# A change to a kernel

A Trainium2 kernel in Tile. Each change is traced through the code before it is run; then its result is given, and at the end why.

## The inputs

From the reference program:

~~~python
D_MODEL = 1024
BATCH = 1
SEQ = 2048
DEPTH = 1
GRID_W = 64
CTX_LEN = 256
N_MIXERS = 3
MIX_SHORTCONV = 0
MIX_HYENA = 1
MIX_ATTN = 2
CONV_W = 3
EPS = 1e-6
HY_ORDER = 2
HY_EMB = 33
HY_BANDS = (HY_EMB - 1) // 2
HY_FILTER_HIDDEN = 64
HY_FAST_DECAY = 0.3
HY_SLOW_DECAY = 1.5
HY_TARGET = 1e-2
HEAD_DIM = 128
N_Q_HEADS = D_MODEL // HEAD_DIM
N_KV_HEADS = 2
Q_PER_KV = N_Q_HEADS // N_KV_HEADS
AXIS_DIM = HEAD_DIM // 2
ROPE_THETA = 10000.0
Q_BLOCK = 128
N_EXPERTS = 16
EC_CAPACITY_FACTOR = 2
D_EXPERT = D_MODEL
kernel_name = "hybrid_conv_hyena_gqa_ec_moe_dit"
_drawn_inputs = setup_inputs
def setup_inputs(seed: int = 0) -> dict:
    key = jax.random.key(seed)
    ks = iter(jax.random.split(key, 40))
    D, F = D_MODEL, D_EXPERT
    nA, nB, nC = (len(_layers_of(k)) for k in range(N_MIXERS))
    QKV = (N_Q_HEADS + 2 * N_KV_HEADS) * HEAD_DIM
    def nrm(shape, s):
        return jax.random.normal(next(ks), shape, jnp.float32) * s
    return {
        "x": nrm((BATCH, SEQ, D), 1.0),
        "c": nrm((BATCH, D), 1.0),
        "ctx": nrm((BATCH, CTX_LEN, D), 1.0),
        "c_ctx": nrm((D,), 1.0),
        "ada_w": nrm((DEPTH, D, 6 * D), 0.5 * D ** -0.5),
        "ada_b": nrm((DEPTH, 6 * D), 0.01),
        "norm_g": 1.0 + nrm((DEPTH, 2, D), 0.02),
        "sc_w_in": nrm((nA, D, 3 * D), D ** -0.5),
        "sc_conv": nrm((nA, CONV_W, D), CONV_W ** -0.5),
        "sc_w_out": nrm((nA, D, D), D ** -0.5),
        "hy_w_in": nrm((nB, D, (HY_ORDER + 1) * D), D ** -0.5),
        "hy_conv": nrm((nB, CONV_W, (HY_ORDER + 1) * D), CONV_W ** -0.5),
        "hy_f_w1": nrm((nB, HY_EMB, HY_FILTER_HIDDEN), HY_EMB ** -0.5),
        "hy_f_b1": nrm((nB, HY_FILTER_HIDDEN), 0.02),
        "hy_f_w2": nrm((nB, HY_FILTER_HIDDEN, HY_FILTER_HIDDEN), HY_FILTER_HIDDEN ** -0.5),
        "hy_f_b2": nrm((nB, HY_FILTER_HIDDEN), 0.02),
        "hy_f_w3": nrm((nB, HY_FILTER_HIDDEN, 2 * HY_ORDER * D), HY_FILTER_HIDDEN ** -0.5),
        "hy_sin_freq": 1.0 + nrm((nB, HY_FILTER_HIDDEN), 0.02),
        "hy_skip": nrm((nB, HY_ORDER, D), 1.0),
        "hy_w_out": nrm((nB, D, D), D ** -0.5),
        "at_w_qkv": nrm((nC, D, QKV), D ** -0.5),
        "at_q_g": 1.0 + nrm((nC, HEAD_DIM), 0.02),
        "at_k_g": 1.0 + nrm((nC, HEAD_DIM), 0.02),
        "at_w_o": nrm((nC, N_Q_HEADS * HEAD_DIM, D), (N_Q_HEADS * HEAD_DIM) ** -0.5),
        "moe_router": nrm((DEPTH, D, N_EXPERTS), D ** -0.5),
        "moe_w_gate": nrm((DEPTH, N_EXPERTS, D, F), D ** -0.5),
        "moe_w_up": nrm((DEPTH, N_EXPERTS, D, F), D ** -0.5),
        "moe_w_down": nrm((DEPTH, N_EXPERTS, F, D), F ** -0.5),
    }
def setup_inputs(seed=0):
    import zlib
    import numpy as np
    out = dict(_drawn_inputs(seed))
    spreads = {}
    factors = {'ada_b': 3.664, 'norm_g': 4.03}
    for name, (base, spread) in spreads.items():
        noise = np.random.default_rng([zlib.crc32(name.encode()), seed]).standard_normal(out[name].shape)
        drawn = base * np.exp(spread * noise) if base else spread * noise
        out[name] = jnp.asarray(drawn.astype(out[name].dtype))
    for name, factor in factors.items():
        out[name] = (out[name] * factor).astype(out[name].dtype)
    return out
~~~

## The kernel

This version passes the check below. Parts that the changes do not touch are left out, as marked.

~~~python
from contextlib import ExitStack
import concourse.bass as bass
import concourse.tile as tile
from concourse import mybir
from concourse._compat import with_exitstack
F32 = mybir.dt.float32
F32R = mybir.dt.float32r
BF = mybir.dt.bfloat16
I32 = mybir.dt.int32
U16 = mybir.dt.uint16
AF = mybir.ActivationFunctionType
ALU = mybir.AluOpType
AX = mybir.AxisListType
PSUM = bass.MemoryType.PSUM
P = 128
D = 1024
L = 2048
E = 16
CAP = 256
KD = D // P
NB = L // P
# ... lines 22 to 33 left out
N_GROUP = 7
AHEAD = 4
def dram(src, offset, ap):
    return bass.AP(tensor=src.tensor, offset=src.offset + offset, ap=ap)
@with_exitstack
def block_kernel(ctx: ExitStack, tc, x, c, ada_w, ada_b, norm_g, w_in, conv, w_out, router, wg, wu, wd, out):
    nc = tc.nc
    ctx.enter_context(tc.manual_schedule())
    consts = ctx.enter_context(tc.tile_pool(name="consts", bufs=1))
# ... lines 43 to 45 left out
    small = ctx.enter_context(tc.tile_pool(name="small", bufs=2))
    n_raw, n_split = 3, 8
    vscr = tc.dram_tile([P, KD, L], F32, name="vscr")
    hscr = tc.dram_tile([L, D], F32, name="hscr")
    hhalf = tc.dram_tile([L, 2, D], U16, name="hhalf")
    fscr = tc.dram_tile([N_GROUP, KD // 2, P, QT], F32, name="fscr")
    rows = tc.dram_tile([3, D], F32, name="rows")
# ... lines 53 to 61 left out
    def row_cols(name, parts, eng=nc.sync):
# ... lines 63 to 65 left out
        for src, offset, n in parts:
            eng.dma_start(t[r:r + n], dram(src, offset, [[P, n], [1, P]]))
# ... lines 68 to 78 left out
    nc.vector.tensor_scalar(s_col, s_col, 1.0, None, op0=ALU.add)
# ... lines 80 to 83 left out
    g2b = consts.tile([P, D], F32, name="g2b")
# ... lines 85 to 93 left out
    def constants(scratch):
        before = consts.tile([P, P], BF, name="before")
        nc.vector.tensor_scalar(before, jp, 0.0, None, op0=ALU.is_gt)
# ... lines 97 to 112 left out
        same, _ = group_of("same", 3, E - 1, [[1, E], [0, 8]])
# ... lines 114 to 118 left out
        mult = consts.tile([P, 5], F32, name="mult")
        nc.gpsimd.iota(mult, pattern=[[4, 5]], base=1, channel_multiplier=0, allow_small_or_imprecise_dtypes=True)
        nc.vector.tensor_scalar(mult, mult, repf, None, op0=ALU.add)
        stepq = consts.tile([P, N_FEW[0] + N_FEW[1], 3], F32, name="stepq")
        biasq = consts.tile([P, N_FEW[0] + N_FEW[1], 2], F32, name="biasq")
        for i in range(N_FEW[0] + N_FEW[1]):
# ... lines 125 to 128 left out
            nc.gpsimd.tensor_scalar(biasq[:, i], mult[:, 3:5], -st, 0.5 * unit, op0=ALU.mult, op1=ALU.add)
# ... lines 130 to 139 left out
            nc.gpsimd.memset(step[:, i:i + 1], st)
            for j in range(2):
                nc.gpsimd.memset(bias[:, i, j:j + 1], 0.5 * (float(1 << LOW) if i < N_HI else 1.0) - (j + 2) * st)
        need = consts.tile([P, 3], F32, name="need")
        nc.gpsimd.memset(need[:, 0:1], float(CAP))
        nc.gpsimd.memset(need[:, 1:3], float(2 * CAP - L))
        zero1 = consts.tile([P, 4], F32, name="zero1")
        nc.gpsimd.memset(zero1, 0.0)
        cnts = [consts.tile([P, 4], F32R, name=f"cnt{i}") for i in range(2)]
        zero1 = zero1[:, 0:1]
        aux = consts.tile([P, E, NB, 5], BF, name="aux")
        nc.gpsimd.iota(aux[:, :, :, 0], pattern=[[0, E], [0, NB]], base=0, channel_multiplier=1,
                       allow_small_or_imprecise_dtypes=True)
        nc.gpsimd.iota(aux[:, :, :, 1], pattern=[[0, E], [1, NB]], base=0, channel_multiplier=0,
                       allow_small_or_imprecise_dtypes=True)
        quick = sameq, rep, stepq, biasq, needq
        return before, ones_b, tri, slot_r, step, bias, need, zero1, cnts, aux, same, quick
    pieces, n_load, n_high, n_done = [], 6, 6, 6
    ws_of = {}
# ... lines 159 to 167 stand in the diff
        if more and more[1] % (n_raw + 2) < 2:
            t = more[0].tile([P] + shape, F32, name="raw", tag="raw", bufs=2)
        else:
            t = wpool.tile([P] + shape, F32, name="raw", tag="raw", bufs=n_raw)
        if more:
            more[1] += 1
# ... lines 174 to 179 stand in the diff
            load_piece(n_load)
            n_load += 1
    def split_high(i):
        nonlocal n_high
        while n_high <= min(i, len(pieces) - 1):
            load_to(n_high)
            t = wpool.tile([P, 2] + pieces[n_high][3], F32R, name="ws", tag="ws", bufs=n_split)
            nc.scalar.activation(t[:, 0], raws[n_high], AF.Copy)
            ws_of[n_high] = t
            n_high += 1
    def split_low(i, eng=None, part=0, n=1):
        nonlocal n_done
        split_high(i)
        t, raw = ws_of[i], raws[i]
        w = pieces[i][3][-1] // n
        s = slice(part * w, (part + 1) * w)
# ... lines 196 to 201 stand in the diff
        while n_done <= min(i, len(pieces) - 1):
            split_low(n_done, eng)
    r_of_last = []
# ... lines 205 to 211 stand in the diff
    w_o = [add_piece(w_out, k * P * D, [[D, P], [1, D]], [D]) for k in range(KD)]
    w_moe = {}
    def add_moe(m, e, h):
        for kk in range(KD // 2):
            for mm_ in (m if isinstance(m, tuple) else (m,)):
                w_moe[mm_, e, h, kk] = add_piece((wg, wu, wd)[mm_], (e * D + 2 * kk * P) * D + h * QT,
                                                 [[D, P], [P * D, 2], [1, QT]], [2, QT])
    for e in range(E + 1):
        for h in range(2):
            if e < E:
                add_moe((0, 1), e, h)
            if e:
                add_moe(2, e - 1, h)
    def rstd_of(src, junk, eng=None):
        ss = small.tile([P, 2], F32, name="ss", tag="ss", bufs=4)
        if eng:
            eng.scalar_tensor_tensor(junk, src, 1.0, src, op0=ALU.mult, op1=ALU.mult, accum_out=ss[:, 0:1])
        else:
            nc.scalar.activation(junk, src, AF.Square, accum_out=ss[:, 0:1])
        nc.gpsimd.tensor_scalar(ss[:, 1:2], ss[:, 0:1], 1.0 / D, EPS, op0=ALU.mult, op1=ALU.add)
# ... lines 232 to 234 left out
    def keys_of(tile_, pS, low):
        n = pS.shape[1]
# ... lines 237 to 243 left out
    def small_tile(name, bufs=2, n=1, dt=F32):
# ... lines 245 to 251 left out
    def search_few(scratch, keys, work):
        sameq, rep, stepq, biasq, needq = quick
        n = keys.shape[2]
        found = []
        for part in range(2):
            key = keys[:, 0]
            if part:
                nc.vector.scalar_tensor_tensor(key, key, found[0], keys[:, 1], op0=ALU.add, op1=ALU.add)
# ... lines 260 to 262 left out
            for i in range(N_FEW[part]):
# ... lines 264 to 266 left out
                for j in (3, 4, 0, 1, 2):
                    hit = scratch(j, n)
                    if j < 3:
                        nc.vector.scalar_tensor_tensor(hit, key, neg, stepq[:, it, j:j + 1].to_broadcast([P, n]),
                                                       op0=ALU.add, op1=ALU.is_ge, accum_out=cnt[:, j:j + 1])
# ... lines 272 to 281 left out
                if not last:
                    nbase = small_tile("nbase", n=2)
                    nc.vector.tensor_scalar(nbase, biasq[:, it + 1], neg, None, op0=ALU.add)
# ... lines 285 to 287 left out
                if not last:
                    nb = small_tile("nb", n=2)
                    nc.vector.scalar_tensor_tensor(nb, hd[:, 20:21].to_broadcast([P, 2]), -st, nbase, op0=ALU.mult,
                                                   op1=ALU.add)
                nn = small_tile("neg", 4)
                nc.vector.tensor_scalar(nn, hd[:, 20:21], -st, neg, op0=ALU.mult, op1=ALU.add)
                neg = nn
            found.append(neg)
# ... lines 296 to 302 left out
    with tc.tile_pool(name="mix", bufs=1) as mix, ExitStack() as ctx_mixd:
        def b4(name, shape=[P, D]):
            return mix.tile(shape, F32, name=name, tag="b4", bufs=4)
        def hl_tile(shape, dt=F32R, name="hl"):
            return mix.tile(shape, dt, name=name, tag="hl", bufs=18)
        def big_tile(shape, dt=F32R, name="ws"):
            return wpool.tile(shape, dt, name=name, tag="ws", bufs=n_split)
        chan = ExitStack()
        cvp = chan.enter_context(tc.tile_pool(name="chan", bufs=1))
        def wide(name, shape=[P, 2 * QT + 4], dt=F32):
            return cvp.tile(shape, dt, name=name, tag="wide", bufs=6)
        def m2(name, n=QT, dt=F32):
            return wide(name, [P, n], dt)
        def junk_tile():
            return m2("junk", D, BF)
        carry = mix.tile([P, KD, 3], F32, name="carry")
        mix.tile([P, 24], F32, name="mixpad")
        nc.gpsimd.memset(carry, 0.0)
        hl, xq = {}, {}
        def load_x(q, b0=0, b1=4):
            xq.setdefault(q, [])
            pair_ = None
            for b in range(b0, b1):
                if q == 1:
                    pair_ = big_tile([P, 2, D], F32, "xt") if b % 2 == 0 else pair_
                    t = pair_[:, b % 2]
                else:
                    t = b4("xt")
                nc.sync.dma_start(t, x[0, q * QT + b * P:q * QT + (b + 1) * P, :])
                xq[q].append(t)
        def norm_x(q, b, eng=None, r=None):
            t = xq[q][b]
            r = r or rstd_of(t, junk_tile())
            if eng is nc.scalar:
# ... lines 337 to 344 left out
        def scale_x(q, k):
            pt, full = pt_hl.pop((q, k)), m2("full")
            t = hl[q, k] = hl_tile([P, 2, QT])
# ... lines 348 to 357 left out
        def load_ada_cols(g):
            k0, n = groups[g]
            ada_t[g] = []
            for r in range(0, KD, 2):
                t = hl_tile([P, 2, 2, n * P], F32)
                ada_t[g].append(t)
                for j in range(2):
                    nc.sync.dma_start(t[:, j], dram(ada_w, (r + j) * P * 6 * D + k0 * P,
                                                    [[6 * D, P], [D, 2], [1, n * P]]))
        def ada_row(g, r):
            return ada_t[g][r // 2][:, r % 2].rearrange("p h c -> p (h c)")
        def ada_cols(g, r0, r1):
            for r in range(r0, r1):
# ... lines 371 to 376 left out
                else:
                    nc.vector.scalar_tensor_tensor(ada_a[g], ada_row(g, r), s_col[:, r:r + 1], ada_a[g],
                                                   op0=ALU.mult, op1=ALU.add)
            if r1 == KD:
                ada_t.pop(g)
# ... lines 382 to 391 left out
        def ada_sum(g):
            ada_mm(g, ada_a.pop(g), ones_f[:, 0:1])
        def ada_fix(g, j):
# ... lines 395 to 398 left out
            if j == groups[g][1] - 1:
                pcols.pop(g)
# ... lines 401 to 408 left out
        def in_out(ps, q, ct):
# ... lines 410 to 414 left out
            u = m2("u", QT + 3)
            nc.gpsimd.tensor_copy(u[:, 0:2], carry[:, ct, 0:2])
            nc.vector.tensor_mul(u[:, 2:2 + QT], cs, pv)
            if last:
                nc.gpsimd.memset(u[:, QT + 2:QT + 3], 0.0)
            y = m2("y", QT + 1)
            nc.scalar.activation(y[:, 0:n], u[:, 1:1 + n], AF.Copy, scale=cw[1][:, ct:ct + 1])
            nc.vector.scalar_tensor_tensor(y[:, 0:n], u[:, 0:n], cw[0][:, ct:ct + 1], y[:, 0:n],
                                           op0=ALU.mult, op1=ALU.add)
            nc.vector.scalar_tensor_tensor(y[:, 0:n], u[:, 2:2 + n], cw[2][:, ct:ct + 1], y[:, 0:n],
                                           op0=ALU.mult, op1=ALU.add)
            nc.vector.tensor_mul(y[:, 1:n], y[:, 1:n], pb[:, 0:n - 1])
            t0 = q * QT
            if q:
                nc.gpsimd.tensor_mul(y[:, 0:1], y[:, 0:1], carry[:, ct, 2:3])
                nc.gpsimd.dma_start(vscr[:, ct, t0 - 1:t0 - 1 + n], y[:, 0:n])
            else:
                nc.gpsimd.dma_start(vscr[:, ct, 0:n - 1], y[:, 1:n])
# ... lines 433 to 449 stand in the diff
                nc.vector.tensor_scalar(ada_acc[g], t, s_col[:, 0:1], None, op0=ALU.mult)
            else:
                nc.vector.scalar_tensor_tensor(ada_acc[g], t, s_col[:, k:k + 1], ada_acc[g], op0=ALU.mult, op1=ALU.add)
            if k == 0:
                bcast_load(dst, ada_b, g * D)
        def ada_end(g, dst):
            for h in range(2):
                pt = tp.tile([P, QT], F32, name="pt", tag="tp")
# ... lines 458 to 466 stand in the diff
            return [mm.tile([P, QT], F32, name="pm", tag="mm") for _ in range(3)]
        w_pair, w_raw = {}, {}
        def W_chan(ps_, ct):
            if ps_ == 0 and ct < 2:
                return lambda k, m: tuple(w_pair[m, k // 4][:, j, k % 4, ct * P:(ct + 1) * P] for j in range(2))
            return lambda k, m: tuple(ws_of[w_chan[ps_, ct, m]][:, j, k] for j in range(2))
        def load_w(g):
            for m in range(3):
                if g == 0:
                    w_raw[m, 0] = wpool.tile([P, 4, 2 * P], F32, name="raw", tag="raw", bufs=n_raw)
                elif g == 2:
                    w_raw[m, 1] = hl_tile([P, 4, 2 * P], F32)
                nc.sync.dma_start(w_raw[m, g // 2][:, 2 * (g % 2):2 * (g % 2) + 2],
                                  dram(w_in, 2 * g * P * 3 * D + m * D, [[3 * D, P], [3 * D * P, 2], [1, 2 * P]]))
        def part_w(g, m):
            return w_pair[m, g // 2], w_raw[m, g // 2], slice(2 * (g % 2), 2 * (g % 2) + 2)
        def high_w(g, ms=range(3)):
            for m in ms:
# ... lines 485 to 502 left out
        vrow, nr = row_cols("v_row", [(ada_b, 0, 16), (norm_g, 0, 8), (conv, 0, 24)], nc.gpsimd)
        rs = [rstd_of(xq[0][b], junk_tile(), nc.vector if b % 2 else None) for b in range(3)]
        norm_x(0, 0, nc.scalar, rs[0])
        rs.append(rstd_of(xq[0][3], junk_tile(), nc.vector))
# ... lines 507 to 513 left out
        nc.vector.scalar_tensor_tensor(A0, bsc_col, 1.0, g0_col, op0=ALU.add, op1=ALU.mult)
# ... lines 515 to 548 left out
            else:
                rs = [rstd_of(xq[1][b], junk_tile()) for b in range(4)]
                for b in range(4):
                    norm_x(1, b, None, rs[b])
            mm_pair(0, k + 1)
            if g < 2:
                load_ada_cols(g + 2)
                load_w(g + 2)
            if g == 1:
                load_x(1)
            if more_g:
                ada_sum(g + 1)
                low_w(g + 1, 0)
            else:
                in_out(pair[0], 0, 0)
                to_hl(1, 0)
            mm_pair(1, k + 1)
        to_hl(1, 1)
        to_hl(1, 2)
# ... lines 568 to 573 stand in the diff
        def full_x(q, k, dst):
            pt = pt_hl.pop((q, k))
            nc.scalar.activation(dst, pt, AF.Identity, scale=A1[:, k:k + 1], bias=sh1[:, k:k + 1])
        def save_full(q, j):
            t = hl_tile([P, 2, QT], F32, "fx")
            for h in range(2):
                turn_x(q, j + 4 * h)
                full_x(q, j + 4 * h, t[:, h])
            for h in range(2):
                nc.gpsimd.dma_start(fscr[group_of_k[q, h], j], t[:, h])
        def load_other(j):
            rows_F[j] = hl_tile([P, 2, QT], F32, "fy")
            for h in range(2):
                nc.sync.dma_start(rows_F[j][:, h], fscr[(B11, B21)[h], j])
        def save_sums(j):
            lo = rows_F.pop(j)
            hi = hl_tile([P, 2, QT], F32, "fx")
            for h in range(2):
                turn_x(3, j + 4 * h)
                full_x(3, j + 4 * h, hi[:, h])
            nc.gpsimd.dma_start(fscr[B22, j], hi[:, 1])
            t = wide("tsum", [P, 2, QT])
            nc.vector.tensor_sub(t[:, 0], hi[:, 0], lo[:, 0])
            nc.gpsimd.dma_start(fscr[T1, j], t[:, 0])
            nc.vector.tensor_sub(t[:, 1], hi[:, 1], t[:, 0])
            nc.gpsimd.dma_start(fscr[T2, j], t[:, 1])
            nc.vector.tensor_sub(hi[:, 0], hi[:, 1], hi[:, 0])
            nc.gpsimd.dma_start(fscr[T3, j], hi[:, 0])
# ... lines 602 to 613 stand in the diff
                for j in range(2):
                    grp[g, 2 * i + j] = t[:, j]
                return
            for j in range(2):
# ... lines 618 to 623 stand in the diff
        def piece_done(i):
            nonlocal n_high, n_done
# ... lines 626 to 632 stand in the diff
            t = blk[n] = hl_tile([P, 2, KD // 2, P], name="sb")
            p, h = ((b, 1), (a, 0), (b, 1), (b, 1), (a, 1), (a, 0), (b, 0))[i]
            full = raw_half(p, h)
            if i == 2:
                nc.vector.tensor_add(full, raw_half(b, 0), full)
            elif i == 3:
                nc.vector.tensor_sub(full, full, raw_half(a, 0))
            elif i == 5:
                nc.vector.tensor_sub(full, full, raw_half(b, 0))
                nc.vector.tensor_sub(raw_half(b, 0), raw_half(a, 1), raw_half(b, 1))
            nc.scalar.activation(t[:, 0], full, AF.Copy)
            nc.vector.tensor_sub(t[:, 1], full, t[:, 0].bitcast(F32))
            if i > 4:
                piece_done(p)
        def product(o, n, first):
            t, g = blk.pop(n), n % N_GROUP
            for j in range(KD // 2):
                r = grp[g, j]
                last = j == KD // 2 - 1
# ... lines 652 to 658 stand in the diff
            o = v[:, 2:2 + 2 * QT]
            nc.vector.tensor_mul(o, c[:, 2:2 + 2 * QT], o)
            nc.gpsimd.tensor_copy(v[:, 0:2], carry[:, ct, 0:2])
            nc.gpsimd.memset(v[:, 2 * QT + 2:2 * QT + 3], 0.0)
            n = 2 * QT + 1
            nc.scalar.activation(c[:, 0:n], v[:, 1:1 + n], AF.Copy, scale=cw[1][:, ct:ct + 1])
        def conv_rest(ct, c, v):
            n = 2 * QT + 1
            nc.vector.scalar_tensor_tensor(c[:, 0:n], v[:, 0:n], cw[0][:, ct:ct + 1], c[:, 0:n],
# ... lines 668 to 676 stand in the diff
            n = N_GROUP * u + i
            if i in (0, 1, 2, 4):
                st[i] = mm.tile([P, QT], F32, name="pm", tag="mm")
            o = st[(0, 1, 2, 1, 4, 1, 2)[i]]
            product(o, n, i in (0, 1, 2, 4))
            if i == 1:
                st["x"] = wide("cx")
            if i == 2:
                st["y"] = wide("cy")
            x, y = st.get("x"), st.get("y")
            q0, q1 = slice(2, 2 + QT), slice(2 + QT, 2 + 2 * QT)
            if i in (1, 2, 3, 5):
                dst = {1: (x, q0), 2: (y, q1), 3: (x, q1), 5: (y, q0)}[i]
                nc.scalar.activation(dst[0][:, dst[1]], o, AF.Copy)
            elif i == 4:
                nc.vector.tensor_add(x[:, q0], x[:, q0], o)
            elif i == 6:
                nc.vector.tensor_add(y[:, q1], y[:, q1], y[:, q0])
                nc.vector.tensor_add(y[:, q0], y[:, q0], st[0])
# ... lines 696 to 722 stand in the diff
                load_x(2 if i == x_step else 3)
            last_i = len(steps) - 1
            ps = new_banks()
            for k in range(KD):
                in_mm(ps, q, W_chan(0, ct), k)
                if (ct, q) == (0, 1) and k + 3 < KD:
                    to_hl(1, k + 3)
                if i in (x_step, x_step + 3) and k in (2, 3, 4, 5):
                    norm_x(2 if i == x_step else 3, k - 2)
                if i == x_step + 1 and k % 2 == 1:
                    save_full(2, k // 2)
                if i == x_step + 3 and k == 7:
                    load_other(0)
                if i in (x_step + 4, x_step + 5) and k in (1, 5):
                    j = 2 * (i - x_step - 4) + k // 4
# ... lines 738 to 753 stand in the diff
                nc.sync.dma_start(rt, dram(router, 0, [[E, P], [E * P, KD], [1, E]]))
# ... lines 755 to 770 stand in the diff
            vb_of[tb] = hl_tile([P, KD, P], F32)
            nc.sync.dma_start(vb_of[tb], vscr[:, :, tb * P:(tb + 1) * P])
        def out_split(tb):
            vb = vb_of.pop(tb)
            vh = hl_tile([P, KD, P])
            vl = hl_tile([P, KD, P])
            nc.scalar.activation(vh, vb, AF.Copy)
# ... lines 778 to 783 stand in the diff
                st = {}
            if n + AHEAD < n_steps:
# ... lines 786 to 816 stand in the diff
        chan.close()
        mixd = ctx_mixd.enter_context(tc.tile_pool(name="mixd", bufs=1, reuse_waits="tile"))
        def m2(name, n=QT, dt=F32):
            return mixd.tile([P, n], dt, name=name, tag="m2", bufs=5)
        def b4(name, shape=[P, D]):
            if name == "xt":
                return mixd.tile(shape, F32, name=name, tag="xt", bufs=3)
            return hl_tile(shape, F32, name)
        junk = mixd.tile([P, D], BF, name="junk")
        xt_of, u_of, ps_of, pl_of, hT_, ex_of, ss_of, r_of, pt_of = ({} for _ in range(9))
        def half(h):
            return slice(h * QT, (h + 1) * QT)
        def out_load_x(tb):
            xt_of[tb] = b4("xt")
            nc.sync.dma_start(xt_of[tb], x[0, tb * P:(tb + 1) * P, :])
        def out_mm(tb, k, hs=(0, 1)):
            ps = ps_of.setdefault(tb, {})
            vh, vl = vs_of[tb]
            w = ws_of[w_o[k]]
# ... lines 836 to 842 left out
        def out_res(tb, h, soon=None):
            if h == 0:
                u_of[tb] = b4("u")
                ss_of[tb] = small.tile([P, 4], F32, name="ss", tag="ss", bufs=4)
            xt, u, ss, s = xt_of[tb], u_of[tb], ss_of[tb], half(h)
            if soon:
# ... lines 849 to 852 left out
                nc.vector.tensor_mul(gA, ps_of[tb][h], g1b[:, s])
# ... lines 854 to 856 left out
            nc.vector.tensor_mul(u[:, s], ps_of[tb][h], g1b[:, s])
            nc.vector.tensor_add(xt[:, s], u[:, s], xt[:, s])
            nc.scalar.activation(junk[:, s], xt[:, s], AF.Square, accum_out=ss[:, h:h + 1])
            nc.vector.tensor_mul(u[:, s], xt[:, s], A2b[:, s])
        def out_rms(tb):
            ss = ss_of.pop(tb)
            nc.gpsimd.tensor_add(ss[:, 2:3], ss[:, 0:1], ss[:, 1:2])
            nc.gpsimd.tensor_scalar(ss[:, 3:4], ss[:, 2:3], 1.0 / D, EPS, op0=ALU.mult, op1=ALU.add)
# ... lines 865 to 871 left out
        def halves_out(tb, u, hs=slice(0, 2)):
            if hs.start == 0:
                uh_of[tb] = hl_tile([P, 2, D], U16)
            uh = uh_of[tb]
            nc.scalar.activation(uh[:, hs], u.bitcast(U16).rearrange("p (d h) -> p h d", h=2)[:, hs], AF.Copy)
            if hs.stop == 2:
                nc.sync.dma_start(hhalf[tb * P:(tb + 1) * P], uh)
                if tb < N_DMA:
                    tr_of[tb] = hl_tile([P, 2 * KD, P], U16)
                    nc.sync.dma_start_transpose(tr_of[tb], uh.rearrange("p h d -> p (h d)"))
        tr_of = {}
        def router_join(tb):
            tr = tr_of.pop(tb).rearrange("p (h k) t -> p h (k t)", h=2)
            full = hl_tile([P, KD, P], F32)
# ... lines 886 to 888 left out
            hi, lo = hT_[tb] = hl_tile([P, KD, P]), hl_tile([P, KD, P])
# ... lines 890 to 895 left out
        def out_h2(tb):
            xt, u = xt_of.pop(tb), u_of.pop(tb)
            for s in (half(0), half(1)):
                nc.vector.scalar_tensor_tensor(u[:, s], u[:, s], r_of[tb][0], sh2b[:, s], op0=ALU.mult, op1=ALU.add)
# ... lines 900 to 902 left out
        def router_t_high(tb, g):
            u = u_of[tb]
            if g == 0:
                hT_[tb] = hl_tile([P, KD, P]), hl_tile([P, KD, P])
# ... lines 907 to 910 left out
        def router_t_low(tb, g):
            s = slice(4 * g, 4 * g + 4)
            nc.vector.tensor_sub(hT_[tb][1][:, s], pt_of.pop((tb, g)), hT_[tb][0][:, s].bitcast(F32))
# ... lines 914 to 932 left out
        def router_four(b0):
# ... lines 934 to 943 left out
            nc.vector.tensor_reduce(sm[:, 4:8], ex, axis=AX.X, op=ALU.add)
# ... lines 945 to 958 left out
        def router_sm(tb):
            pl = pl_of.pop(tb)
            sm = small.tile([P, 3], F32, name="sm", tag="sm", bufs=4)
            lg = small.tile([P, E], F32, name="lg", tag="lg", bufs=2)
            r = r_of.pop(tb)[1]
# ... lines 964 to 976 left out
        def router_gate(tb):
            a, ex = affh[:, tb // 8, :, tb % 8], ex_of.pop(tb)
# ... lines 979 to 983 left out
        def shift_logits():
            st = b4("st")
            for g in range(2):
                pt = tp.tile([P, 4, P], F32, name="pt", tag="tp")
                for j in range(4):
                    nc.tensor.transpose(pt[:, j], sh2b[:, (4 * g + j) * P:(4 * g + j + 1) * P], identf)
# ... lines 990 to 1011 left out
                router_sm(tb - 2)
                router_gate(tb - 2)
            if k in (4, 5) and tb >= N_DMA:
                router_t(tb, k - 4)
            joins = k == 5 and 1 <= tb < N_DMA + 1
            if k == 5 and tb + 2 < NB:
                out_split(tb + 2)
            if joins:
                parts = router_join(tb - 1)
            if k == 5:
                out_h2(tb)
            if joins:
                router_low(tb - 1, parts)
            if k == 7:
                if tb >= N_DMA:
                    router_mm(tb)
                halves_out(tb, u_last[0])
        for tb in range(NB - 1):
            if tb + 2 < NB:
# ... lines 1031 to 1036 stand in the diff
                elif k == 3:
                    shift_logits()
                elif k == 5:
                    out_split(1)
        tb = NB - 1
        out_load_x(tb)
        for k in range(KD):
            out_mm(tb, k, (0,))
            behind(tb - 1, k)
        for k in range(KD):
            out_mm(tb, k, (1,))
            if k == 0:
                out_res(tb, 0)
                router_sum(tb - 1)
                router_sm(tb - 1)
                router_gate(tb - 1)
            if k == 4:
                gA, xA = m2("gA"), m2("xA")
                nc.vector.tensor_mul(gA, g1b[:, half(1)], A2b[:, half(1)])
                nc.vector.tensor_mul(xA, xt_of[tb][:, half(1)], A2b[:, half(1)])
# ... lines 1057 to 1069 left out
        def spare(it):
            if it < 4:
                s = slice(it * CAP, (it + 1) * CAP)
                nc.vector.scalar_tensor_tensor(u[:, s], u[:, s], r, sh2b[:, s], op0=ALU.mult, op1=ALU.add)
# ... lines 1074 to 1084 left out
    def search(key, base, unit, n):
        neg, nb = zero1, bias[:, base]
        for i in range(n):
            st = unit * 4.0 ** (n - 1 - i)
            cnt = cnts[i % 2]
            for j in range(3):
                hit = route.tile([P, CAP], BF, name="hit", tag="hit", bufs=3)
                if j == 0:
                    nc.vector.scalar_tensor_tensor(hit, key, neg, step[:, base + i:base + i + 1].to_broadcast([P, CAP]),
                                                   op0=ALU.add, op1=ALU.is_ge, accum_out=cnt[:, 0:1])
# ... lines 1095 to 1097 left out
            if i + 1 < n:
                nbase = small_tile("nbase2", n=2)
                nc.vector.tensor_scalar(nbase, bias[:, base + i + 1], neg, None, op0=ALU.add)
# ... lines 1101 to 1107 left out
            nc.vector.tensor_scalar(nn, hd[:, 3:4], -st, neg, op0=ALU.mult, op1=ALU.add)
            if i + 1 < n:
                nb = small_tile("nb2", n=2)
                nc.vector.scalar_tensor_tensor(nb, hd[:, 3:4].to_broadcast([P, 2]), -st, nbase, op0=ALU.mult,
                                               op1=ALU.add)
# ... lines 1113 to 1115 left out
    def slots(e0, n, T, name):
# ... lines 1117 to 1119 left out
        slot = route.tile([P, n, NB], F32, name="slot" + name, bufs=1)
# ... lines 1121 to 1125 left out
        rows = min(4, n) * 2 * NB
        cols = [ge[:, 4 * g:4 * g + min(4, n)].rearrange("p e m b -> p (e m b)") for g in range(max(1, n // 4))]
        pcount = tp.tile([rows, len(cols)], F32, name="pcount", tag="tp")
        for g, t in enumerate(cols):
            nc.tensor.matmul(pcount[:, g:g + 1], t, ones_b, start=(g == 0), stop=True, skip_group_check=True)
        count = route.tile([rows, len(cols)], BF, name="count" + name, bufs=1)
        nc.vector.tensor_copy(count, pcount)
        nc.vector.tensor_tensor(blk(slot), af, Tb, op=ALU.is_lt)
        yield
        prefix = tp.tile([P, n, 2, NB], F32, name="prefix", tag="tp")
        for g, t in enumerate(cols):
            o = prefix[:, 4 * g:4 * g + min(4, n)].rearrange("p e m b -> p (e m b)")
            nc.tensor.matmul(o, before, t, start=(g == 0), stop=False, skip_group_check=True)
            nc.tensor.matmul(o, count[:, g:g + 1].to_broadcast([rows, P]), tri[0:rows, 0:rows], start=False, stop=True,
# ... lines 1140 to 1142 left out
        nc.vector.scalar_tensor_tensor(slot, slot, float(2 * L), place[:, :, 0], op0=ALU.mult, op1=ALU.add)
# ... lines 1144 to 1149 left out
        nc.vector.scalar_tensor_tensor(row, mask[:, :, :, 1], float(-P), slot, op0=ALU.mult, op1=ALU.add)
# ... lines 1151 to 1155 left out
    def search_all():
# ... lines 1157 to 1161 left out
        nc.vector.scalar_tensor_tensor(keys[:, 0], keys[:, 0], t_hi, keys[:, 1], op0=ALU.add, op1=ALU.add)
# ... lines 1163 to 1167 left out
    moe = ctx.enter_context(tc.tile_pool(name="moe", bufs=1, reuse_waits="tile"))
# ... lines 1169 to 1181 left out
    def pick(e):
        oh, ax = oh_of.pop(e)
# ... lines 1184 to 1189 left out
        nc.vector.scalar_tensor_tensor(idx, pk[:, :, 1], float(P), pk[:, :, 0], op0=ALU.mult, op1=ALU.add)
        xs_of[e] = []
        for s in range(2):
            if e:
                xs, src = moe.tile([P, 2 * D], U16, name="xs", tag="xs", bufs=2), hhalf.rearrange("t h d -> t (h d)")
            else:
                xs, src = moe.tile([P, D], F32, name="xs", tag="xs", bufs=2), hscr
            nc.gpsimd.indirect_dma_start(
                out=xs, out_offset=None, in_=src,
                in_offset=bass.IndirectOffsetOnAxis(ap=idx[:, s:s + 1], axis=0))
            xs_of[e].append(xs)
        gate = small.tile([P, 2], F32, name="gate", tag="gate", bufs=4)
        nc.vector.tensor_add(gate, pk[:, :, 2], pk[:, :, 3])
        nc.vector.tensor_add(gate, gate, pk[:, :, 4])
        idx_of[e], gate_of[e] = idx, gate
# ... lines 1205 to 1221 left out
    def join(e, s):
        tr = tr_of.pop((e, s)).rearrange("p (h k) t -> p h (k t)", h=2)
# ... lines 1224 to 1231 left out
    def gate_up(e, fh, between=lambda k: None):
# ... lines 1233 to 1236 left out
        for kk in range(KD // 2):
            for j in range(2):
# ... lines 1239 to 1242 left out
                while n_done <= min(n, len(pieces) - 1):
# ... lines 1244 to 1266 left out
    def index_parts(parts):
        ixs = small_tile("tbits", n=3, dt=I32)
        for i, (s, c0, n) in enumerate(parts):
            ix = ix_of[s, c0] = ixs[:, i:i + 1]
            nc.vector.tensor_scalar(ix, idx_of[E - 1][:, s:s + 1], float(D // n), float(c0 // n), op0=ALU.mult,
                                    op1=ALU.add)
    def scatter_part(s, c0, n):
# ... lines 1274 to 1276 left out
        st = nc.gpsimd.indirect_dma_start(
            out=out.rearrange("b t (c d) -> (b t c) d", d=n), out_offset=bass.IndirectOffsetOnAxis(ap=ix, axis=0),
            in_=ot_of[E - 1][s][:, c0:c0 + n], in_offset=None, compute_op=ALU.add)
        for b in parts_of_last:
            tc.declare_no_dep(st.ins, b.ins, reason="an expert's rows are distinct")
        parts_of_last.append(st)
    def last_down(ps, product):
        ots = ot_of[E - 1]
        def finish(s, o, c0, n):
            nc.vector.scalar_tensor_tensor(ots[s][:, c0:c0 + n], o, gate_of[E - 1][:, s:s + 1], g2b[:, c0:c0 + n],
# ... lines 1287 to 1301 left out
    def down(e, dh, between=lambda kk: None):
# ... lines 1303 to 1309 left out
        for kk in range(KD // 2):
            between(kk)
            split_to(w_moe[2, e, dh, kk] + n_split - 1)
# ... lines 1313 to 1319 left out
        if dh == 0:
            ot_of[e] = [moe.tile([P, D], F32, name="ot", tag="ot", bufs=3) for _ in range(2)]
        ots = ot_of[e]
        c0 = slice(dh * H, (dh + 1) * H)
        for s in range(2):
            nc.vector.scalar_tensor_tensor(ots[s][:, c0], ps[s], gate_of[e][:, s:s + 1], g2b[:, c0],
# ... lines 1326 to 1331 left out
        if dh == 1:
            for s in range(2):
                if s:
                    nc.gpsimd.memset(spacer, 0.0)
                st = nc.gpsimd.indirect_dma_start(
                    out=out_rows, out_offset=bass.IndirectOffsetOnAxis(ap=idx_of[e][:, s:s + 1], axis=0),
                    in_=ots[s], in_offset=None, compute_op=ALU.add)
                if s == 0:
                    scat[e] = st
                else:
                    tc.declare_no_dep(st.ins, scat[e].ins, reason="an expert's rows are distinct")
# ... lines 1343 to 1346 left out
    more[:] = [moe, 0]
# ... lines 1348 to 1357 left out
    split_to(first + 3)
# ... lines 1359 to 1388 left out
_INS = ["x", "c", "ada_w", "ada_b", "norm_g", "sc_w_in", "sc_conv", "sc_w_out", "moe_router",
        "moe_w_gate", "moe_w_up", "moe_w_down"]
def kernel(**inputs):
# ... lines 1392 to 1396 left out
    for name in _INS:
        a = np.ascontiguousarray(inputs[name])
        arrays[f"in_{name}_dram"] = a
        args.append(nc.dram_tensor(f"in_{name}_dram", a.shape, mybir.dt.from_np(a.dtype), kind="ExternalInput").ap())
    args.append(nc.dram_tensor("out_0_dram", (1, L, D), F32, kind="ExternalOutput").ap())
# ... lines 1402 to 1405 left out
~~~

## The check

Each version is built for the chip and then run in the instruction-level simulator with its race detector on. The run must end, and the outputs must be finite and agree with the reference within bounds. A version can fail by a data race, a semaphore race, a deadlock, NaN or inf, wrong values, a read of memory that it has not written, or a refusal by the build. The simulator fills memory that was never written with NaN and refuses most reads of bytes that still belong to an earlier tile. Tile gives a tile its slot at its first write; tiles of one tag take their slots in the order in which the code first writes them, while other ready work may be reordered; a deadlock over slots is found when the kernel is built. The race detector takes semaphore waits and drains, with what follows from them, as order. Queue order serves between TensorE's matmuls and transposes, except in the row-tile case below; on another engine it does not order a compute instruction's write after an earlier compute instruction's read, whatever the distance. It also counts as data races, when nothing orders them, two engines on one PSUM bank and 32-partition quadrant, reads included; two matmuls from different row tiles of one tiling mode into one bank and quadrant; and two Pool instructions in which different Q7 cores both read or both write the same 16 partitions, the cores being counted from each operand's start partition. A wait on an engine's compute instruction covers its earlier compute instructions. Most reads of SBUF or PSUM bytes last written under another tensor's name are refused, padding included.

## Change 1, to the kernel above

~~~diff
--- before.py
+++ after.py
@@ -159,9 +159,9 @@
     def add_piece(src, offset, ap, shape):
         pieces.append((src, offset, ap, shape))
         return len(pieces) - 1
-    raws, more = {}, []
+    raws, more, extra = {}, [], []
     def depth():
-        return n_raw + (2 if more else 0)
+        return n_raw + (2 if more else 0) + len(extra)
     load_by = [nc.sync]
     def load_piece(i):
         src, offset, ap, shape = pieces[i]
@@ -174,6 +174,14 @@
         load_by[0].dma_start(t, dram(src, offset, ap))
         raws[i] = t
     load_end = [6]
+    def load_here(t):
+        nonlocal n_load
+        i = n_load
+        src, offset, ap, shape = pieces[i]
+        nc.sync.dma_start(t, dram(src, offset, ap))
+        raws[i] = t
+        extra.append(i)
+        n_load += 1
     def load_to(i):
         nonlocal n_load
         while n_load <= min(i, len(pieces) - 1, load_end[0] - 1):
@@ -196,6 +204,8 @@
         (eng or nc.vector).tensor_sub(t[:, 1, ..., s], raw[..., s], t[:, 0, ..., s].bitcast(F32))
         if part == n - 1:
             raws.pop(i)
+            if i in extra:
+                extra.remove(i)
             n_done += 1
             load_to(i + depth())
     def split_to(i, eng=None):
@@ -205,7 +215,7 @@
     w_chan = {}
     units = []
     for c in range(0, KD, 2):
-        units += [((0, c), (0, c + 1)), ((1, c), (2, c)), ((1, c + 1), (2, c + 1))]
+        units += [((1, c), (2, c)), ((1, c + 1), (2, c + 1)), ((0, c), (0, c + 1))]
     for ps_, order in enumerate(([(m, ct) for ct in range(KD) for m in range(3)], [x for u in units for x in u])):
         for m, ct in order:
             w_chan[ps_, ct, m] = add_piece(w_in, m * D + ct * P, [[3 * D, P], [3 * D * P, KD], [1, P]], [KD, P])
@@ -433,17 +443,17 @@
             if not last:
                 nc.gpsimd.tensor_copy(carry[:, ct, 0:2], u[:, QT:QT + 2])
                 nc.vector.tensor_copy(carry[:, ct, 2:3], pb[:, QT - 1:QT])
-        def bcast_load(dst, src, off):
-            nc.sync.dma_start(dst, dram(src, off, [[0, P], [1, D]]))
-        ada_acc, ada_in, ada_dst = {}, {}, {}
-        def ada_load(g, k):
+        def bcast_load(dst, src, off, eng=nc.sync):
+            eng.dma_start(dst, dram(src, off, [[0, P], [1, D]]))
+        ada_acc, ada_in, ada_dst, ada_g = {}, {}, {}, []
+        def ada_load(g, k, eng=nc.sync):
             ada_in[g, k] = b4("aw")
-            nc.sync.dma_start(ada_in[g, k], ada_w[0, k * P:(k + 1) * P, g * D:(g + 1) * D])
+            eng.dma_start(ada_in[g, k], ada_w[0, k * P:(k + 1) * P, g * D:(g + 1) * D])
         def ada_add(g, k, dst=None):
             t = ada_in.pop((g, k))
             if dst is None:
                 if k == 0:
-                    ada_dst[g] = b4("dst")
+                    ada_dst[g] = g2b if g == 5 else b4("dst")
                 dst = ada_dst[g]
             if k == 0:
                 ada_acc[g] = b4("acc")
@@ -458,9 +468,7 @@
                 nc.tensor.matmul(pt, ones_f, ada_acc[g][:, h * QT:(h + 1) * QT], start=True, stop=True)
                 nc.vector.tensor_add(dst[:, h * QT:(h + 1) * QT], pt, dst[:, h * QT:(h + 1) * QT])
             if g == 4:
-                gt = b4("gt")
-                bcast_load(gt, norm_g, D)
-                nc.vector.scalar_tensor_tensor(dst, dst, 1.0, gt, op0=ALU.add, op1=ALU.mult)
+                nc.vector.scalar_tensor_tensor(dst, dst, 1.0, ada_g.pop(), op0=ALU.add, op1=ALU.mult)
             if g < 5:
                 nc.gpsimd.dma_start(rows[g - 2:g - 1], dst[0:1])
         def new_banks():
@@ -568,6 +576,18 @@
         load_end[0] = len(pieces)
         load_to(n_done + n_raw - 1)
         pend = (pair[1], 0, 1)
+        def ada_step(g, t):
+            if t == KD + 1:
+                ada_end(g, ada_dst[g])
+            if 0 < t <= KD:
+                ada_add(g, t - 1)
+            if (g, t) == (4, KD):
+                ada_g.append(b4("gt"))
+                bcast_load(ada_g[0], norm_g, D, nc.gpsimd)
+            if t == 0:
+                ada_load(g, 0, nc.gpsimd)
+            if t + 1 < KD:
+                ada_load(g, t + 1, nc.gpsimd)
         T4, B11, T1, T2, B21, T3, B22 = range(N_GROUP)
         group_of_k = {(2, 0): B11, (2, 1): B21, (3, 1): B22}
         rows_F = {}
@@ -602,12 +622,19 @@
             nc.vector.tensor_sub(lo[:, 1], lo[:, 1], t[:, 1])
             nc.gpsimd.dma_start(fscr[T4, j], lo[:, 1])
         grp, full_of = {}, {}
-        def load_full(g, i):
+        halves = [(T4, 0), (T4, 1), (B11, 0), (B11, 1), (T1, 0), (T1, 1), (B21, 0), (B21, 1), (T3, 0), (T3, 1),
+                  (T2, 0), (T2, 1), (B22, 0), (B22, 1)]
+        in_big = [(T4, 0), (T4, 1), (B11, 0), (B11, 1), (T1, 0), (T2, 0), (T2, 1), (B22, 0)]
+        def load_full(s):
+            if s >= len(halves):
+                return
+            g, i = halves[s]
             full_of[g, i] = b4("fu", [P, 2, QT])
             nc.sync.dma_start(full_of[g, i], fscr[g, 2 * i:2 * i + 2].rearrange("j p t -> p j t"))
-        def split_full(g, i):
+        def split_full(s):
+            g, i = halves[s]
             f = full_of.pop((g, i))
-            if g <= T2:
+            if (g, i) in in_big:
                 t = big_tile([P, 2, 2, QT], name="tg")
                 nc.scalar.activation(t[:, :, 0], f, AF.Copy)
                 nc.vector.tensor_sub(t[:, :, 1], f, t[:, :, 0].bitcast(F32))
@@ -618,6 +645,9 @@
                 t = grp[g, 2 * i + j] = hl_tile([P, 2, QT], name="tg")
                 nc.scalar.activation(t[:, 0], f[:, j], AF.Copy)
                 nc.vector.tensor_sub(t[:, 1], f[:, j], t[:, 0].bitcast(F32))
+        def refill(s):
+            split_full(s)
+            load_full(s + 4)
         blk = {}
         def raw_half(i, h):
             return raws[i][:, 4 * h:4 * h + 4]
@@ -626,7 +656,7 @@
             raws.pop(i)
             n_high = n_done = i + 1
             load_to(i + depth())
-        first_s = w_chan[1, 0, 0]
+        first_s = w_chan[1, 0, 1]
         def make_block(n):
             u, i = divmod(n, N_GROUP)
             a, b = first_s + 2 * u, first_s + 2 * u + 1
@@ -652,7 +682,7 @@
                 nc.tensor.matmul(o, t[:, 0, j], r[:, 0], start=(first and j == 0), stop=False, skip_group_check=True)
                 nc.tensor.matmul(o, t[:, 1, j], r[:, 0], start=False, stop=False, skip_group_check=True)
                 nc.tensor.matmul(o, t[:, 0, j], r[:, 1], start=False, stop=last, skip_group_check=True)
-        gates, later = {}, {}
+        convs, later = {}, {}
         def at(n, f):
             later.setdefault(n, []).append(f)
         def conv_start(ct, c, v):
@@ -668,9 +698,10 @@
                                            op0=ALU.mult, op1=ALU.add)
             nc.vector.scalar_tensor_tensor(c[:, 0:n], v[:, 2:2 + n], cw[2][:, ct:ct + 1], c[:, 0:n],
                                            op0=ALU.mult, op1=ALU.add)
-        def conv_gate(ct, c):
+        def conv_gate(ct, gate):
             n = 2 * QT + 1
-            nc.vector.tensor_mul(c[:, 1:n], c[:, 1:n], gates.pop(ct)[:, 2:2 + n - 1])
+            c = convs.pop(ct)
+            nc.vector.tensor_mul(c[:, 1:n], c[:, 1:n], gate[:, 2:2 + n - 1])
             nc.gpsimd.tensor_mul(c[:, 0:1], c[:, 0:1], carry[:, ct, 2:3])
             nc.gpsimd.dma_start(vscr[:, ct, L - n:L], c[:, 0:n])
         def unit_step(u, i, st):
@@ -696,27 +727,20 @@
                 nc.vector.tensor_add(x[:, q1], x[:, q1], o)
                 (m, ct), (_, ct2) = units[u]
                 if m == 0:
-                    gates[ct], gates[ct2] = x, y
+                    at(n + 1, lambda: conv_gate(ct, x))
+                    at(n + 2, lambda: conv_gate(ct2, y))
                 else:
+                    convs[ct] = x
                     at(n + 1, lambda: conv_start(ct, x, y))
                     at(n + 2, lambda: conv_rest(ct, x, y))
-                    at(n + 3, lambda: conv_gate(ct, x))
         end_plain = w_chan[0, KD - 1, 2]
         steps = [(ct, q) for ct in range(KD) for q in range(2) if q or ct > 1]
-        todo, ready = [(5, k) for k in range(KD)], []
         x_step = 5
         for i, (ct, q) in enumerate(steps):
             in_out(*pend)
             if i == 5:
                 for t in cnts:
                     nc.vector.tensor_copy(t, zero1.to_broadcast([P, 4]))
-            for g, k in ready:
-                ada_add(g, k, g2b)
-                if k == KD - 1:
-                    ada_end(g, g2b)
-            ready, todo = todo[:2], todo[2:]
-            for g, k in ready:
-                ada_load(g, k)
             nxt = w_chan[0, ct, 2]
             split_to(min(end_plain, nxt + (1 if q % 2 == 0 else 3)))
             if i in (x_step, x_step + 3):
@@ -738,16 +762,22 @@
                     save_sums(j)
                     if j < 3:
                         load_other(j + 1)
-                if i == last_i - 1 and k == 7:
+                if i < x_step and k % 2 == 1:
+                    t = 4 * i + k // 2
+                    ada_step(*((5, t) if t < KD + 2 else (3, t - KD - 2)))
+                if i == last_i - 2 and k == 7:
                     for s in range(4):
-                        load_full(s // 2, s % 2)
+                        load_full(s)
+                if i == last_i - 1:
+                    if k in (1, 2, 4, 5, 7):
+                        refill((1, 2, 4, 5, 7).index(k))
+                    if k in (3, 6):
+                        make_block((3, 6).index(k))
                 if i == last_i:
-                    if k in (1, 3, 5, 6):
-                        make_block((1, 3, 5, 6).index(k))
-                    if k in (1, 2, 4, 6, 7):
-                        s = (1, 2, 4, 6, 7).index(k)
-                        split_full(s // 2, s % 2)
-                        load_full((s + 4) // 2, s % 2)
+                    if k in (1, 2, 3, 6, 7):
+                        refill(5 + (1, 2, 3, 6, 7).index(k))
+                    if k in (4, 5):
+                        make_block(k - 2)
             pend = (ps, q, ct)
             if i == 3:
                 before, ones_b, tri, slot_r, step, bias, need, zero1, cnts, aux, same, quick = constants(m2)
@@ -755,16 +785,9 @@
                 nc.scalar.activation(rts[:, :, 0], rt, AF.Copy)
                 nc.vector.tensor_sub(rts[:, :, 1], rt, rts[:, :, 0].bitcast(F32))
         at(0, lambda: in_out(*pend))
-        for s in range(5, 2 * N_GROUP):
-            n = (0, 0, 1, 1, 2, 2, 3, 4, 4)[s - 5]
-            def refill(g=s // 2, i=s % 2):
-                split_full(g, i)
-                if 2 * g + i + 4 < 2 * N_GROUP:
-                    load_full((2 * g + i + 4) // 2, i)
-            at(n, refill)
-        todo = [(g, k) for g in (2, 3, 4) for k in range(KD)]
+        for n in range(4):
+            at(n, lambda s=10 + n: refill(s))
         n_steps = N_GROUP * len(units)
-        ready, fin = [], []
         st = {}
         bc = {}
         def out_load(tb):
@@ -778,6 +801,7 @@
             nc.vector.tensor_sub(vl, vb, vh.bitcast(F32))
             vs_of[tb] = vh, vl
         vb_of, vs_of = {}, {}
+        W_LOADS, W_SPLITS = (3, 2), {3: 0, 1: 2, 0: 3}
         for n in range(n_steps):
             u, i = divmod(n, N_GROUP)
             if i == 0:
@@ -786,31 +810,29 @@
                 make_block(n + AHEAD)
             for f in later.pop(n, []):
                 f()
-            if n >= 5 and n % 3 == 2:
-                for g in fin:
-                    ada_end(g, ada_dst[g])
-                fin = []
-                for g, k in ready:
-                    ada_add(g, k)
-                    if k == KD - 1:
-                        fin = [g]
-                ready, todo = todo[:1], todo[1:]
-                for g, k in ready:
-                    ada_load(g, k)
+            if n >= 6 and n % 4 == 2:
+                t = n // 4 - 1
+                if t < KD + 2:
+                    ada_step(2, t)
+                if t >= KD:
+                    ada_step(4, t - KD)
             unit_step(u, i, st)
             left = n_steps - 1 - n
-            if left < 5:
-                split_to(w_o[(1, 3, 5, 6, 7)[4 - left]])
+            if left == 5:
+                for g, name in ((2, "g1b"), (4, "A2b"), (3, "sh2b")):
+                    bc[g] = b4(name)
+                    nc.gpsimd.dma_start(bc[g], bass.AP(tensor=rows.tensor, offset=rows.offset + (g - 2) * D, ap=[[0, P], [1, D]]))
             if left == 4:
                 out_load(0)
-            if left == 2:
+            if left in W_LOADS:
+                load_here(hl_tile([P, D], F32, "wr"))
+            if left in W_SPLITS:
+                split_to(w_o[W_SPLITS[left]])
+            if left == 1:
                 out_split(0)
-            if left == 1:
                 out_load(1)
-                for g, name in ((2, "g1b"), (4, "A2b"), (3, "sh2b")):
-                    bc[g] = b4(name)
-                    nc.sync.dma_start(bc[g], bass.AP(tensor=rows.tensor, offset=rows.offset + (g - 2) * D, ap=[[0, P], [1, D]]))
         g1b, A2b, sh2b = bc[2], bc[4], bc[3]
+        split_to(w_o[5])
         for n in sorted(later):
             for f in later[n]:
                 f()
@@ -1031,6 +1053,7 @@
                 out_load(tb + 2)
             out_load_x(tb)
             for k in range(KD):
+                split_to(w_o[min(k + 5, KD - 1)])
                 out_mm(tb, k)
                 if tb:
                     behind(tb - 1, k)
~~~

### Trace

1. The diff in order.
 - `add_piece` area: `extra` added, and `depth()` grows by `len(extra)`.
 - `load_here(t)`: loads piece `n_load` into a given tile.
 - `split_low`: drops the index from `extra`.
 - `units`: the two m=1/m=2 units now precede the m=0 unit.
 - `bcast_load`, `ada_load`: gain `eng`; group 5 uses `g2b` as its destination.
 - `ada_end`: takes the norm_g tile from `ada_g`.
 - `ada_step`: new, on tag "b4".
 - `halves`, `in_big`, `load_full(s)`, `split_full(s)`, `refill`: new order and tags ("ws" or "hl").
 - `first_s`, `convs`, `conv_gate`: follow the unit order.
 - Plain steps: ada work for i<5, full loads one step earlier.
 - Unit loop: ada at n%4==2, `bc` loads at left 5, `load_here` at left 3 and 2, w_o splits reduced.
 - tb loop: remaining w_o splits.

2. Piece numbering. Plain pieces are 0..23 and unit pieces 24..47, so `w_o` is 48..55. The first unit is ((1,0),(2,0)). Its first piece has key `w_chan[1, 0, 1]` = 24, which is what `first_s` names. With u=11, a=46 and b=47. Numbering agrees.

3. Does the new unit order use a product before it exists? Units per pair are A (1,c)/(2,c), B (1,c+1)/(2,c+1), C (0,c)/(0,c+1). A and B set `convs[ct] = x` and queue start at n+1 and rest at n+2. C finishes 14 or 7 steps later and queues `conv_gate(ct, x)` at n+1 and `conv_gate(ct2, y)` at n+2. Both keys exist by then, and the lambdas capture locals of one `unit_step` call. For the last unit, n=83, the gates stand at 84 and 85, run by `for n in sorted(later)`. They write `vscr` columns 1023..2047. The early `out_load(0)` and `out_load(1)` read columns 0..255, so they need nothing from them.

4. Tag "wide", bufs=6. During C, the A and B results are held, plus C's x and y: four. The next A allocates "cx" at i=1, after the first two gates were emitted at i=0 and i=1. At most five or six overlap, and each wait points at an earlier instruction.

5. Early ada work. t = 4*i + k//2 runs 0..19; t=0..9 gives (5, 0..9), t=10..19 gives (3, 0..9). For group 3: t=0 loads aw0 and aw1; t=1 writes acc, dst and aw2. Live before aw2: aw0, aw1, acc, dst, four slots; aw0 is read by `ada_add(3,0)` emitted just before. Group 5 needs one less because dst is `g2b`. End is (3,9) at i=4, k=7. `load_x(2)` at i=5 takes four "b4" slots, released by the last matmul, the add and the rows DMA, all earlier. No cycle.

6. Late ada work. n=6 gives t=0 and n=42 gives t=9, where (2,9) ends. Group 4 starts at t=8, n=38: dst2 and acc2 live plus aw0 and aw1, four. At n=42 `ada_end(2)` comes first, then acc4, dst4 and aw2 are written. acc4 waits for a TensorE read already queued, and dst4 and aw2 need the slots that acc4's read of aw0 and the rows DMA already issued free. At n=70 (4,8) adds the last part and loads "gt": dst, acc, gt. At n=74 `ada_end(4)` pops it. n=78 and n=82 call `ada_step(4, 10)` and `(4, 11)`, where every condition is false. The full tiles leave "b4" with refill(13) at n=3, before n=6.

7. `rows`. Row 1 is written at i=4, row 0 at n=42, row 2 at n=74. `bc` loads are at left 5, n=78. Are they ordered? The Trainium skill's DMA page says a queue does not order a read after an earlier DMA's write; a completion wait is needed. The AP uses `tensor=rows.tensor`, so access tracking has the same tensor to go by, and all three writes precede in program order. Three `bc` tiles fit four slots.

8. Does "ws" (8 slots) have room for full tiles one step early? steps has 14 entries, last_i=13. At i=11 `split_to` reaches 20+3=23, so no plain split follows. At i=12 pieces 21..23 are live; refills 0..4 are (T4,0),(T4,1),(B11,0),(B11,1),(T1,0), all in `in_big`: 3+5=8. At i=13 refills 5..9 are (T1,1), B21, T3, all "hl". At n=0,1,2 refills 10, 11, 12 take three "ws" slots, freed by pieces 21..23 after i=13. The total is exactly eight.

9. "hl", 18 slots. Before i=12, 16 input tiles are live; blocks 0 and 1 at k=3 and 6 add two, while `hl[0, k]` retires at this last q=0 pass. At i=13: 8+2 live, refill 5 gives 12, 6 gives 14, 7 gives 16, blocks 2 and 3 give 18 with `hl[1, 0..]` already retiring. In the units: groups take (T1,1) 2 + B21 4 + T3 4 + (B22,1) 2 = 12, blocks at most 5, so 17. At n=80: groups 10, blocks 3, vb 1, wr 1 = 15. Room remains.

10. Are group tiles ready before their product? Products need T2 at n=3 (refills 10, 11 at n=0, 1), B21 at n=4 and T3 at n=5 (ready), B22 at n=6 (n=2, 3). `load_full(s+4)` covers 4..13 and returns above. `fscr` is complete after `save_sums(3)` at i=10; the first load is at i=11, k=7. Blocks 0 and 1 read raws 24 and 25, loaded when 21 and 22 were split.

11. Loads at the tail. Block 83 is made at n=79, `piece_done(47)` calls `load_to(50)`, n_load=51. n=80: `load_here` takes 51; splitting 48 gives depth 4, `load_to(52)`, raw tiles 49, 50, 52. n=81: `load_here` takes 53, depth 5. n=82: splits 49 and 50 load 54 and 55; raw tiles 52, 54, 55. n=83: 51 is split, depth 4, `load_to(55)` adds nothing. `split_to(w_o[5])`: 52 loads 56 (raw 54, 55, 56); 53 leaves `extra`, depth 3, adds nothing. The ring never needs a fourth slot. A wr tile is [P, D] F32, 4 KiB, the shape of a w_o piece.

12. w_o in tb 0. Before `out_mm(0, k)` splits reach k+5: w_o[5], [6], [7]. Eight "ws" slots hold them once group tiles retire, the last, (B22,0), with product 83, already issued. Pieces are split before every use.

13. New engine operands: plain float32 DMAs issued from GpSimd, DRAM to SBUF, no cast; the skill allows these. No new PSUM reader; `ada_end` uses tag "tp" as an ordinary matmul with a Vector add after it.

14. Weighing: no ordering, slot count or index broke. The riskiest places are the exactly full "ws" tag, closed by `in_big` giving 5+3 around pieces 21..23, and the `rows` read, closed by three writes before n=78 in one tracked tensor. The omitted lines on early "b4" use leave a small doubt. The forecast is that this version passes.

Verdict before the run: it passes the check (chance of passing: 83 in 100).

### Result

The version passed the check. It also gave the right result on a Trainium2 chip.

## Why change 1 passed

A near version deadlocked:

~~~text
DeadlockException: Deadlock detected!
Tile aw_2367 (needed by I-2368, InstDMACopy from kernel.py::451) is waiting for a slot of tag 'b4' of pool 'mix' (bufs=4); all of that tag's slots are held by acc_2245, dst_2244, fu_2341, fu_2355.
If the tiles on a line above must be live at the same time, raise bufs= for their tag or give some of them another tag.
  line 1434, in kernel: with tile.TileContext(nc) as tc:
~~~

From that version to this one:

~~~diff
--- before.py
+++ after.py
@@ -454,5 +454,5 @@
             if dst is None:
                 if k == 0:
-                    ada_dst[g] = b4("dst")
+                    ada_dst[g] = g2b if g == 5 else b4("dst")
                 dst = ada_dst[g]
             if k == 0:
@@ -736,6 +736,5 @@
         end_plain = w_chan[0, KD - 1, 2]
         steps = [(ct, q) for ct in range(KD) for q in range(2) if q or ct > 1]
-        todo, ready = [(5, k) for k in range(KD)], []
-        x_step, done = 5, False
+        x_step = 5
         for i, (ct, q) in enumerate(steps):
             in_out(*pend)
@@ -743,13 +742,4 @@
                 for t in cnts:
                     nc.vector.tensor_copy(t, zero1.to_broadcast([P, 4]))
-            if done:
-                ada_end(5, g2b)
-            done = False
-            for g, k in ready:
-                ada_add(g, k, g2b)
-                done = k == KD - 1
-            ready, todo = todo[:2], todo[2:]
-            for g, k in ready:
-                ada_load(g, k)
             nxt = w_chan[0, ct, 2]
             split_to(min(end_plain, nxt + (1 if q % 2 == 0 else 3)))
@@ -773,6 +763,7 @@
                     if j < 3:
                         load_other(j + 1)
-                if 1 <= i - x_step - 5 <= 3 and k % 2 == 1:
-                    ada_step(3, 4 * (i - x_step - 6) + k // 2)
+                if i < x_step and k % 2 == 1:
+                    t = 4 * i + k // 2
+                    ada_step(*((5, t) if t < KD + 2 else (3, t - KD - 2)))
                 if i == last_i - 2 and k == 7:
                     for s in range(4):
~~~

The tight resource is tag "b4" of pool "mix", with `bufs=4`. It serves the "aw", "acc", "dst" and "gt" tiles of the row sums, and the "fu" tiles of `load_full`, whose first four loads fill all four slots at i=11, k=7.

`if i < x_step and k % 2 == 1:` runs groups 5 and 3 as t=0..19 in i=0..4. The end of group 3 (t=19: i=4, k=7) therefore precedes `load_x(2)` and every "fu". Group 2 starts at n=6, after `refill(13)` at n=3. `ada_dst[g] = g2b if g == 5 else b4("dst")` keeps group 5 writing `g2b`, since `ada_step` passes no `dst`.

The near version ran `ada_step(3, ...)` at i=11..13. The accumulator and destination live from t=1 until `ada_end` at t=9 (i=13, k=3), across the "fu" loads and refills. The message shows exactly this: an "aw" waits while `acc_2245`, `dst_2244` and two "fu" tiles hold the tag. With two slots pinned, the four-deep prefetch and the alternating "aw" loads do not fit. Which two halves the "fu" tiles carry is not named; likely their splits stand behind the waiting load. The deciding rule is the message's: the tag's slots must suffice for tiles live together.

The trace in hindsight. The forecast was right. Step 5 decided it, with step 6 for the later groups: group 3 ends at i=4, and group 2 begins after the last "fu" is split. The recounts of pieces (24, 48), steps (14, 84), "ws" (3+5=8), "hl" (17, 15) and the tail loads agree with the code. Step 4's "At most five or six overlap" was an estimate; by issue order four conv tiles are live at the end of a C unit. Step 7 rested on an inference about tracking of `rows.tensor`; the result settles that this version's order is accepted. Step 5 never set group 3's span beside the "fu" loads. Step 14's doubt about left-out early "b4" use is settled for this version.

To carry over. When an accumulation is spread over a loop and shares a slot tag with a prefetch, list the tiles that stay live from its first to its last step, and check that no full-depth prefetch of that tag falls inside that span.
